# A change to a kernel

A Trainium2 kernel in raw Bass. Each change is traced through the code before it is run; then its result is given, and at the end why.

## The inputs

From the reference program:

~~~python
D_MODEL = 1024
BATCH = 1
SEQ = 256
DEPTH = 2
DEC_BATCH = 8
DEC_SEQ = 8
PAST_LEN = 2048
PAGE_SIZE = 128
N_A_LAYERS = DEPTH // 2
N_B_LAYERS = DEPTH - N_A_LAYERS
FFN_DIM = 2816
GDN_HEADS = 8
GDN_DK = 128
GDN_DV = 128
GDN_QK_DIM = GDN_HEADS * GDN_DK
GDN_V_DIM = GDN_HEADS * GDN_DV
GDN_CONV_DIM = 2 * GDN_QK_DIM + GDN_V_DIM
GDN_IN_DIM = GDN_CONV_DIM + GDN_V_DIM + 2 * GDN_HEADS
CONV_W = 4
GDN_CHUNK = 64
MLA_HEADS = 8
Q_LORA = 512
KV_LORA = 256
NOPE_DIM = 128
ROPE_DIM = 64
V_HEAD_DIM = 128
QK_HEAD_DIM = NOPE_DIM + ROPE_DIM
ROPE_THETA = 10000.0
Q_BLOCK = 128
EPS = 1e-6
kernel_name = "yoco_gdn_mla_macaron_decode_step"
~~~

The reference program's inputs, by name, type and shape:

~~~text
x_prompt: float32 [1, 256, 1024]
x_sample: float32 [8, 8, 1024]
state_gdn: float32 [1, 8, 8, 128, 128]
state_conv: float32 [1, 8, 3, 3072]
cache_ckv: float32 [160, 128, 256]
cache_kpe: float32 [160, 128, 64]
page_table: int32 [8, 16]
norm_pre: float32 [2, 3, 1024]
norm_post: float32 [2, 3, 1024]
ffn_in: float32 [2, 2, 1024, 5632]
ffn_out: float32 [2, 2, 2816, 1024]
gdn_w_in: float32 [1, 1024, 4112]
gdn_conv_w: float32 [1, 4, 3072]
gdn_dt_bias: float32 [1, 8]
gdn_a_log: float32 [1, 8]
gdn_norm: float32 [1, 128]
gdn_w_out: float32 [1, 1024, 1024]
mla_kvin_norm: float32 [1024]
mla_w_dkv: float32 [1024, 320]
mla_kv_norm: float32 [256]
mla_w_uk: float32 [256, 1024]
mla_w_uv: float32 [256, 1024]
mla_w_dq: float32 [1, 1024, 512]
mla_q_norm: float32 [1, 512]
mla_w_uq: float32 [1, 512, 1536]
mla_w_o: float32 [1, 1024, 1024]
~~~

## The kernel

This version passes the check below. Parts that the changes do not touch are left out, as marked.

~~~python
from contextlib import ExitStack
import numpy as np
import concourse.bass as bass
from concourse import mybir
from concourse.alu_op_type import AluOpType as ALU
ACT = mybir.ActivationFunctionType
AX = mybir.AxisListType
F32 = mybir.dt.float32
F32R = mybir.dt.float32r
I32 = mybir.dt.int32
P = 128
D_MODEL, SEQ, DEC_B, DEC_S = 1024, 256, 8, 8
FFN_DIM, HEADS, CONV_W = 2816, 8, 4
PAST, PAGE, KV_LORA, ROPE, NOPE, Q_LORA = 2048, 128, 256, 64, 128, 512
# ... lines 15 to 18 left out
CHUNK = 16 * P
# ... lines 20 to 22 left out
SEQ_PAGES = PAST // PAGE
# ... lines 24 to 27 left out
PARTS = [("ffn0", HT + HT // 2), ("gates", 1), ("qkv", 12), ("z", 4), ("gdn_out", 4), ("ffn1", HT + HT // 2),
         ("kv", 2), ("ffn2", HT + HT // 2), ("dq", 2), ("uq", 3), ("uk", 1), ("uv", 1), ("mla_out", 4),
         ("ffn3", HT + HT // 2)]
BASE, NCHUNK = {}, 0
for _name, _n in PARTS:
    BASE[_name] = NCHUNK
    NCHUNK += _n
CONSTS = [("ident", P), ("mask_p", P), ("mask_s", NSMP), ("level", NLEV * P), ("reset", TOK),
# ... lines 36 to 46 left out
def constants():
# ... lines 48 to 51 left out
    put("ident", np.eye(P, dtype=np.float32))
    put("mask_p", (j <= i).astype(np.float32))
    js, is_ = np.arange(NSMP)[:, None], np.arange(NSMP)[None, :]
    same = js // DEC_S == is_ // DEC_S
# ... lines 56 to 84 left out
def build(nc, io):
    ctx = ExitStack()
    with ctx:
        def sb(name, shape, dt=F32, where=ctx):
            return where.enter_context(nc.sbuf_tensor(name, shape, dt))
        def sem(name):
            return ctx.enter_context(nc.semaphore(name))
        raw = [sb(f"raw{i}", [P, CHUNK]) for i in range(2)]
# ... lines 93 to 112 left out
        ctok = sb("ctok", [P, 3, KV_LORA])
        pages = sb("pages", [1, NPAGES], I32)
        ident = con[:, 0:P]
# ... lines 116 to 131 left out
        AW = 27672
# ... lines 133 to 138 left out
        marena = sb("marena", [P, AW - H2 - 2 * 2 * HEADS * TOK], F32, s3)
# ... lines 140 to 142 left out
        bank = [psum[:, i, :] for i in range(8)]
# ... lines 144 to 147 left out
        raw_landed = [sem(f"raw_landed{i}") for i in range(2)]
        hi_ready, lo_ready, chunk_done = sem("hi_ready"), sem("lo_ready"), sem("chunk_done")
        con_landed, x_landed, ones_set = sem("con_landed"), sem("x_landed"), sem("ones_set")
        halfpost_set = sem("halfpost_set")
        y_done, y_copied, y_squared, y_summed = sem("y_done"), sem("y_copied"), sem("y_squared"), sem("y_summed")
        stat_done, ln_done, rpost_ready, rpre_ready = sem("stat_done"), sem("ln_done"), sem("rpost_ready"), sem("rpre_ready")
        y_scaled, y_copied_act = sem("y_scaled"), sem("y_copied_act")
        x_ready, x_squared, x_summed = sem("x_ready"), sem("x_squared"), sem("x_summed")
        h_hi_ready, h_lo_ready = sem("h_hi_ready"), sem("h_lo_ready")
        g_ready, u_ready, e_ready, d_ready = sem("g_ready"), sem("u_ready"), sem("e_ready"), sem("d_ready")
        rd_ready, gu_ready, hid_ready = sem("rd_ready"), sem("gu_ready"), sem("hid_ready")
        hid_hi_ready, hid_lo_ready = sem("hid_hi_ready"), sem("hid_lo_ready")
        out_done = sem("out_done")
        def load_chunk(sp, c0, pair=0):
            c = c0 + 2 * pair
            if c0 >= 2:
                sp.wait_ge(lo_ready, c - 1)
            sp.dma_start(raw[c0 % 2][:, :], io["wts"][bass.ds(c, 1), :, :].rearrange("a p n -> p (a n)")) \
              .then_inc(raw_landed[c0 % 2], 16)
        def split_hi(act, c0, pair=0):
# ... lines 168 to 172 left out
            act.activation(w_hi[c0 % 2][:, :], raw[c0 % 2][:, :], ACT.Copy).then_inc(hi_ready, 1)
        def split_lo(eng, c0, pair=0):
            if isinstance(pair, int) and c0 + 2 * pair >= NCHUNK:
                return
            eng.wait_ge(hi_ready, c0 + 2 * pair + 1)
            eng.wait_ge(lo_ready, c0 + 2 * pair)
            eng.tensor_tensor(w_lo[c0 % 2][:, :], raw[c0 % 2][:, :], w_hi[c0 % 2][:, :].bitcast(F32),
                              ALU.subtract).then_inc(lo_ready, 1)
        def wtile(w, c0, t, n=P):
            return w[c0 % 2][:, t * P:t * P + n]
        def dense_in(pe, c0, pair, N, K, outs, src_hi, src_lo):
            pe.wait_ge(hi_ready, c0 + 2 * pair + 1)
            for n in range(N):
# ... lines 186 to 188 left out
                if n == 0:
                    pe.wait_ge(lo_ready, c0 + 2 * pair + 1)
# ... lines 191 to 193 left out
        def dense_pair(pe, c0, outs0, outs1, first, stat_q):
            pe.wait_ge(hi_ready, c0 + 1)
            pe.wait_ge(lo_ready, c0 + 1)
# ... lines 197 to 219 left out
            pe.wait_ge(lo_ready, c0 + 2)
# ... lines 221 to 224 left out
        def dense_out(pe, c0, pair, srcs, start, stop, done_sem=None, taken=None):
            pe.wait_ge(hi_ready, c0 + 2 * pair + 1)
            pe.wait_ge(lo_ready, c0 + 2 * pair + 1)
            for m in range(KT):
# ... lines 229 to 231 left out
                for kk, (s_hi, s_lo) in enumerate(srcs):
                    pe.matmul(o, wtile(w_hi, c0, 2 * m + kk), s_hi, start=(start and kk == 0), stop=False)
                    pe.matmul(o, wtile(w_hi, c0, 2 * m + kk), s_lo, start=False, stop=False)
# ... lines 235 to 255 left out
        def post_dve_sum(dve, s, gcol, c1=None):
# ... lines 257 to 274 left out
            if c1 is not None:
                dve.wait_ge(raw_landed[c1 % 2], 16 * (c1 // 2 + 1))
                dve.wait_ge(chunk_done, c1 - 1)
                dve.tensor_copy(w_hi[c1 % 2][:, :], raw[c1 % 2][:, :]).then_inc(hi_ready, 1)
# ... lines 279 to 369 left out
        def ffn_pe(pe, f, stat_q=None, late=None):
# ... lines 371 to 391 left out
            def down(c0, k, pair=0, **kw):
                srcs = [(hid_hi[:, bass.ds(k + q, 1), :].rearrange("p a t -> p (a t)"),
                         hid_lo[:, bass.ds(k + q, 1), :].rearrange("p a t -> p (a t)")) for q in range(2)]
# ... lines 395 to 405 left out
        def ffn_act(act, f):
            c = BASE[f"ffn{f}"]
            def tile(i, c0, t, pair=0, j=0):
# ... lines 409 to 416 left out
                act.activation(hid_hi[:, bass.ds(t, 1), :].rearrange("p a t -> p (a t)"), f_h[i][:, :], ACT.Copy) \
# ... lines 418 to 428 left out
        def ffn_dve(dve, f):
            c = BASE[f"ffn{f}"]
            def tile(i, c0, t, pair=0):
# ... lines 432 to 439 left out
                one = lambda a: a[:, bass.ds(t, 1), :].rearrange("p a t -> p (a t)")
# ... lines 441 to 521 left out
        s0_landed, gate_copied = sem("s0_landed"), sem("gate_copied")
        gate_act, gate_dve, cols_t, cols_ready = sem("gate_act"), sem("gate_dve"), sem("cols_t"), sem("cols_ready")
        pre_ready, conv_first, conv_step, conv_exp = sem("pre_ready"), sem("conv_first"), sem("conv_step"), sem("conv_exp")
        silu_step, sig_ready, qkv_ready, pad_ready = sem("silu_step"), sem("sig_ready"), sem("qkv_ready"), sem("pad_ready")
        QK0 = 8
        zr_ready, z_ready = sem("zr_ready"), sem("z_ready")
        packed, pack_out = sem("packed"), sem("pack_out")
        qk_sq, qk_summed, qk_r, factor_wide, qk_normed = sem("qk_sq"), sem("qk_summed"), sem("qk_r"), sem("factor_wide"), sem("qk_normed")
        gr_done, eg_ready, dt_diff, dt_exp, dt_ready = sem("gr_done"), sem("eg_ready"), sem("dt_diff"), sem("dt_exp"), sem("dt_ready")
        kb_ready, lkqk_done, ltqt_ready = sem("kb_ready"), sem("lkqk_done"), sem("ltqt_ready")
        tk_done, tk_ready, qg_ready = sem("tk_done"), sem("tk_ready"), sem("qg_ready")
        lm_ready, x_done, x_taken, pq_ready = sem("lm_ready"), sem("x_done"), sem("x_taken"), sem("pq_ready")
        d_done, q_done, q_taken = sem("d_done"), sem("q_done"), sem("q_taken")
        e_pe, e_act, e_dve = sem("e_pe"), sem("e_act"), sem("e_dve")
        vx_ready, su_done, s0_decayed, s0_ready = sem("vx_ready"), sem("su_done"), sem("s0_decayed"), sem("s0_ready")
        st_out, sp_out = sem("st_out"), sem("sp_out")
        o_sq, o_r, o_step = sem("o_sq"), sem("o_r"), sem("o_step")
        ss_out, oh_ready, ol_ready = sem("ss_out"), sem("oh_ready"), sem("ol_ready")
        def gdn_in_pe(pe):
# ... lines 541 to 554 left out
            for k, r in enumerate([b_row, row(6), row(7), g_row]):
                for u, (t0, n) in enumerate(UT):
                    last = pe.matmul(bank[5][0:n, (k * 3 + u) * 8:(k * 3 + u) * 8 + 8], r[:, t0:t0 + n],
                                     ident[0:HEADS, 0:HEADS], start=True, stop=True)
# ... lines 559 to 566 left out
        def gdn_in_act(act):
# ... lines 568 to 587 left out
            def chunk(i, t, c0, pair):
                for n in range(2):
                    act.wait_ge(pre_ready, 2 * (t + n + 1))
                    act.wait_ge(qkv_ready, 2 * (t + n) + 2)
                    one = pre[:, bass.ds(t + n, 1), 0:CONVN].rearrange("p a n -> p (a n)")
                    w0 = par[:, bass.ds(POFF["conv"] + CONV_W * (t + n), 1)]
# ... lines 594 to 611 left out
        def gdn_in_dve(dve):
# ... lines 613 to 647 left out
            def front(i, t, c0, pair=0):
                dve.wait_ge(chunk_done, c0 + 2 * pair + 1)
                for n in range(2):
                    b = bank[2 * (c0 % 2) + n]
                    one = pre[:, bass.ds(t + n, 1), :].rearrange("p a n -> p (a n)")
# ... lines 653 to 657 left out
                for w in range(1, CONV_W):
                    for n in range(2):
# ... lines 660 to 663 left out
                        one = pre[:, bass.ds(t + n, 1), w:w + CONVN].rearrange("p a n -> p (a n)")
                        dve.scalar_tensor_tensor(out=cb[2 * i + n], in0=one,
                                                 scalar=par[:, bass.ds(POFF["conv"] + CONV_W * (t + n) + w, 1)],
                                                 in1=cb[2 * i + n], op0=ALU.mult, op1=ALU.add).then_inc(conv_step, 1)
            def silu(i, t):
                for n in range(2):
                    c, e = C_OFF[2 * i + n], E_OFF[2 * i + n]
                    dve.wait_ge(sig_ready, t + n + 1)
                    one = qkvz[:, bass.ds(t + n, 1), :].rearrange("p a n -> p (a n)")
# ... lines 673 to 703 left out
        def gdn_in_pool(pool):
# ... lines 705 to 714 left out
            pool.dma_start(io["conv_t"], arena[:, A_PACK:A_PACK + 24 * 27]).then_inc(pack_out, 16)
            pool.wait_ge(qkv_ready, QK0 + 48)
            pool.dma_start(at(A_PRE, G * DEC_B * P), io["s0"][0]).then_inc(s0_landed, 16)
# ... lines 718 to 721 left out
        def qk_pe(pe, z):
# ... lines 723 to 731 left out
            else:
                pe.wait_ge(qk_r, 1)
                for t in range(8 * (z - 2), 8 * (z - 2) + 8):
                    if t >= 3:
                        pe.wait_ge(qk_normed, t - 2)
                    elif t == 0:
                        pe.wait_ge(cols_ready, 2)
                    pe.matmul(bank[5 + t % 3][:, 0:TOK], ident[0:NQK, t:t + 1].to_broadcast([NQK, P]), q_row,
# ... lines 740 to 761 left out
        def core_pe(pe, g):
# ... lines 763 to 776 left out
            for i in range(G):
                pick = ident[0:HEADS, G * g + i:G * g + i + 1].to_broadcast([HEADS, P])
# ... lines 779 to 791 left out
            for u, (t0, n) in enumerate(UT):
                if u > 0:
                    pe.wait_ge(ltqt_ready, 6 * g + 2 * u)
                for i in range(G):
                    pe.transpose(bank[TKB[u][0]][0:n, i * P:(i + 1) * P], k(i, u), ident)
                for i in range(G):
                    last = pe.transpose(bank[TKB[u][1]][0:n, i * P:(i + 1) * P], v(i, u), ident)
# ... lines 799 to 807 left out
            def transpose_p(lv, u):
                n = UT[u][1]
                pe.wait_ge(pq_ready, pq_at(g, lv, u))
                for i in range(G):
                    last = pe.transpose(ebank(u)[:, i * n:(i + 1) * n], U(PM, i, u), ident[0:n, 0:n])
                last.then_inc(q_done, 1)
            for lv in range(NLEV + 1):
                for u in range(3):
                    n = UT[u][1]
                    if (lv, u) in SI:
# ... lines 818 to 820 left out
                        for i in range(G):
                            rhs = ident[0:n, 0:n] if lv == 0 else U(PM, i, u)
# ... lines 823 to 874 left out
            for i in range(G):
                last = pe.transpose(bank[7][0:NSMP, i * P:(i + 1) * P], VNT[:, i, :], ident)
# ... lines 877 to 890 left out
            for i in range(G):
# ... lines 892 to 897 left out
                if i == 2:
                    pe.wait_ge(o_r, g + 1)
                    pe.wait_ge(e_dve, NE_DVE * g + 6)
                    for n in range(G):
                        pe.matmul(bank[OWB[n]][:, 0:TOK], ident[0:G, n:n + 1].to_broadcast([G, P]), o_row,
# ... lines 903 to 910 left out
        def core_act(act, g):
# ... lines 912 to 919 left out
            for lv in range(1, NLEV + 1):
                for u in range(3):
                    t0, n = UT[u]
                    if (lv, u) in XI:
                        act.wait_ge(x_done, NST * g + SI[(lv, u)] + 1)
                        src = bank[3 * u][:, 0:512] if u < 2 else bank[6][0:NSMP, 0:G * NSMP]
                        act.activation(XM[0:n, :, t0:t0 + n], src.rearrange("p (h n) -> p h n", h=G), ACT.Copy) \
                           .then_inc(x_taken, 1)
                    if (lv - 1, u) in XI:
                        act.wait_ge(q_done, len(XS) * g + XI[(lv - 1, u)] + 1)
                        src = bank[3 * u + 2][:, 0:512] if u < 2 else bank[7][0:NSMP, G * NSMP:2 * G * NSMP]
                        act.activation(QM[0:n, :, t0:t0 + n], src.rearrange("p (h n) -> p h n", h=G), ACT.Copy) \
# ... lines 932 to 934 left out
            act.activation(NW1, e(0, P), ACT.Copy).then_inc(e_act, 1)
            act.wait_ge(e_pe, NE_PE * g + 3)
            act.activation(NQ(g)[:, :, 0, :], e(2, NSMP), ACT.Copy).then_inc(e_act, 1)
            act.wait_ge(e_pe, NE_PE * g + 4)
            act.activation(S1, e(3, P), ACT.Copy).then_inc(e_act, 1)
            act.wait_ge(e_pe, NE_PE * g + 6)
            act.activation(VNT, bank[6][:, :].rearrange("p (h w n) -> p h w n", h=G, w=2)[:, :, 0, :], ACT.Copy) \
# ... lines 942 to 980 left out
        def core_dve2(dve, g):
            for lv, u in STEPS:
# ... lines 983 to 987 left out
                if lv == 0:
                    idb = ident[0:n, 0:n].unsqueeze(1).to_broadcast([n, G, n])
# ... lines 990 to 1061 left out
        def core_pool(pool, g):
# ... lines 1063 to 1083 left out
            pool.dma_start(io["sgp"][g], at(G * P, G * P)).then_inc(sp_out, 16)
            pool.wait_ge(s0_ready, 2 * G * (g + 1))
            pool.dma_start(io["sgs"][g], at(A_PRE, G * DEC_B * P)).then_inc(ss_out, 16)
            if g + 1 < NG:
                pool.wait_ge(ss_out, 16 * (g + 1))
                pool.dma_start(at(A_PRE, G * DEC_B * P), io["s0"][g + 1]).then_inc(s0_landed, 16)
# ... lines 1090 to 1092 left out
        def gout_act(act):
# ... lines 1094 to 1096 left out
            for h in range(HEADS):
                act.activation(h_hi[:, h, :], y[:, h, :], ACT.Copy).then_inc(oh_ready, 1)
# ... lines 1099 to 1109 left out
        kv_taken, kv_sq, kv_sum, latent_r, kv_step, kv_rot, kv_ready = (sem(n) for n in (
            "kv_taken", "kv_sq", "kv_sum", "latent_r", "kv_step", "kv_rot", "kv_ready"))
        kv_out = sem("kv_out")
# ... lines 1113 to 1125 left out
        def kv_act(act):
# ... lines 1127 to 1136 left out
            rsqrt_act(act, bank[4][:, 0:TOK], STATS["ckv"], r_post[:, :], 1 / KV_LORA, latent_r)
# ... lines 1138 to 1154 left out
            for ct in range(2):
                dve.scalar_tensor_tensor(out=ckvT[:, ct, :], in0=ckvT[:, ct, :], scalar=pp("kvn", ct), in1=r_post[:, :],
                                         op0=ALU.mult, op1=ALU.mult).then_inc(kv_ready, 1)
            dve.wait_ge(kv_rot, 1)
            dve.tensor_tensor(kp_s, bank[5][0:ROPE, 0:TOK], cc("sin", TOK, ROPE), ALU.mult).then_inc(kv_step, 1)
            dve.wait_ge(kv_step, 2)
            dve.tensor_tensor(kpeT[:, :], kp_c, kp_s, ALU.add).then_inc(kv_ready, 1)
        def kv_pool(pool):
            pool.wait_ge(kv_ready, 3)
            pool.dma_start(io["ckv_t"], ckvT[:, :, :]).then_inc(kv_out, 16)
            pool.dma_start(io["kpe_t"], kpeT[:, :]).then_inc(kv_out, 16)
        NP = DEC_B // 2
        QP = 4
        NQT = SEQ_PAGES // QP
        NUN = NP * NQT
        HP = PAGE // 2
        PGW = 2 * P + HP
        UW = QP * 2 * PGW
        CW_ = QP * 2 * 2 * P
        NTS = 3
        qlat = marena[:, 0:16 * TOK].rearrange("p (c h t) -> p c h t", c=2, h=HEADS)
        o_ = 16 * TOK
        uoff = [h_plain[:, 0:UW], h_plain[:, UW:2 * UW], marena[:, o_:o_ + UW]]
# ... lines 1178 to 1184 stand in the diff
        RQ, RT = (BASE["uk"] + 1) % 2, BASE["uk"] % 2
        qpk = raw[RT][:, 0:3 * NP * P].rearrange("p (c b q) -> p c b q", c=3, b=NP)
        pts = raw[RQ][:, 0:QP * P].rearrange("p (g q) -> p g q", g=QP)
        ptn = raw[RQ][0:NSMP, 512:512 + NP * P].rearrange("p (b q) -> p b q", b=NP)
        osb = raw[RQ][:, 1024:1024 + KV_LORA]
        ps_ = [yflat[:, i * 256:(i + 1) * 256] for i in range(4)]
        pt_ = [yflat[:, 1024 + i * 256:1024 + (i + 1) * 256].rearrange("p (k q) -> p k q", k=2) for i in range(2)]
        pbuf = [yflat[:, 1536 + i * 512:1536 + (i + 1) * 512] for i in range(2)]
        pst = ssx
        sn = r_post[:, 0:NP * NSMP]
        oacc = [sqx[p][:, 0:KV_LORA] for p in range(NP)]
        ust = lambda i, j: lnv[:, 8 * i + j:8 * i + j + 1]
# ... lines 1197 to 1202 stand in the diff
             "qpe_ready", "uk_done", "qlat_ready", "ctok_ready"))
        (ps_done, ps_masked, ps_max, ps_exp, ps_norm, pt_done, pt_taken, po_done, po_hi, po_lo) = (sem(n) for n in (
            "ps_done", "ps_masked", "ps_max", "ps_exp", "ps_norm", "pt_done", "pt_taken", "po_done", "po_hi", "po_lo"))
        (q_packed, n_scores, n_stat, n_exp, n_tr, n_trt, n_pv, n_acc) = (sem(n) for n in (
            "q_packed", "new_scores", "new_stat", "new_exp", "new_transposed", "new_t_taken", "new_values",
            "new_acc"))
        (s_done, s_mx, s_exp, s_alpha, s_tr, s_trt, c_tr, c_dve, c_act, pv_page, s_l, s_o, s_nrm, s_ot, s_hi, s_lo) = (
            sem(n) for n in ("scores_done", "unit_max", "numerators", "unit_alpha", "num_transposed", "num_t_taken",
                             "page_transposed", "plain_dve", "plain_act", "values_page", "denominator", "values_merged",
                             "out_normed", "out_transposed", "out_hi", "out_lo"))
        qlat0_ready = sem("qlat0_ready")
        PU = [(h, qt) for h in range(HEADS) for qt in range(2)]
        def mla_q_pe(pe):
            c = BASE["dq"]
            dense_pair(pe, c, [bank[0][:, 0:TOK], bank[1][:, 0:TOK]], [bank[2][:, 0:TOK], bank[3][:, 0:TOK]], 5 * KT, 4)
            for u, (t0, n) in enumerate(UT):
                b = bank[6] if u < 2 else bank[7]
                for ct in range(2):
                    o = (u % 2) * 256 + ct * P
                    last = pe.transpose(b[0:n, o:o + P], ckvT[:, ct, t0:t0 + n], ident)
            last.then_inc(kv_rot, 1)
            pe.wait_ge(dq_taken, 1)
            keep_busy(pe, 4, 0)
# ... lines 1226 to 1237 left out
            c = BASE["uk"]
            pe.wait_ge(hi_ready, c + 1)
            pe.wait_ge(lo_ready, c + 1)
# ... lines 1241 to 1260 left out
        def mla_q_act(act):
# ... lines 1262 to 1271 left out
            for t in range(4):
                act.wait_ge(dq_n, t + 1)
                act.activation(ol_hi[:, 8 + t, :], qd[:, t, :], ACT.Copy).then_inc(qn_hi, 1)
            c = BASE["uq"]
            for half_ in range(2):
                act.wait_ge(chunk_done, c + 1 + half_)
                for n in range(4):
                    act.activation(ol_hi[:, 4 * half_ + n, :], bank[4 * half_ + n][:, 0:TOK], ACT.Copy).then_inc(qn_hi, 1)
                split_hi(act, c + 2 + half_)
            act.wait_ge(chunk_done, c + 3)
            for n in range(4):
                act.activation(y[:, n, :], bank[n][:, 0:TOK], ACT.Copy).then_inc(qp_taken, 1)
            split_hi(act, c + 4)
            for h in range(HEADS):
                act.wait_ge(uk_done, 2 * h + 1)
                act.activation(qlat[:, 0, h, :], bank[(2 * h + 4) % 8][:, 0:TOK], ACT.Copy).then_inc(qlat0_ready, 1)
        def mla_q_dve(dve):
# ... lines 1289 to 1305 left out
            dve.tensor_copy(ctok[0:NSMP, 2, :], bank[7][0:NSMP, 0:KV_LORA]).then_inc(ctok_ready, 1)
# ... lines 1307 to 1329 left out
            for h in range(HEADS):
                if h < HEADS - 1:
                    dve.wait_ge(uk_done, 2 * h + 2)
                else:
                    dve.wait_ge(chunk_done, BASE["uk"] + 1)
# ... lines 1335 to 1337 left out
                rows = slice(ROPE * q, ROPE * q + ROPE)
                dve.wait_ge(qp_step, 4 + n + 1)
                dve.tensor_tensor(qpe[:, h, :], y[rows, 4 + n, :], y[rows, n, :], ALU.add).then_inc(qpe_ready, 1)
        S_BANK, PS_BANK, PP_BANK, PO_BANK, T_BANK, V_BANK, C_BANK = 0, 2, 3, 3, 4, 5, (6, 7)
# ... lines 1342 to 1351 left out
        def p_numerators_pe(pe, m):
# ... lines 1353 to 1356 left out
            for kt in range(qt + 1):
                last = pe.transpose(bank[PP_BANK][:, kt * P:(kt + 1) * P], ps_[m % 4][:, kt * P:(kt + 1) * P], ident)
# ... lines 1359 to 1374 left out
        def p_transposed_act(act, m):
# ... lines 1376 to 1379 left out
            act.activation(pt_[m % 2][:, 0:qt + 1, :],
                           bank[PP_BANK][:, 0:(qt + 1) * P].rearrange("p (k q) -> p k q", k=qt + 1), ACT.Copy) \
               .then_inc(pt_taken, 1)
        def p_high_act(act, m):
            h, qt = PU[m]
            act.wait_ge(po_done, m + 1)
            act.activation(ol_hi[:, 2 * h:2 * h + 2, qt * P:(qt + 1) * P],
                           bank[PO_BANK][:, 0:2 * P].rearrange("p (c q) -> p c q", c=2), ACT.Copy).then_inc(po_hi, 1)
# ... lines 1388 to 1415 left out
        def new_scores_pe(pe):
            pe.wait_ge(q_packed, 4)
            ks = slice(SEQ, TOK)
            for p in range(NP):
                o = bank[V_BANK][:, p * NSMP:(p + 1) * NSMP]
# ... lines 1421 to 1424 left out
        def new_bank(p):
            return bank[PO_BANK if p < 2 else V_BANK][:, (p % 2) * KV_LORA:(p % 2 + 1) * KV_LORA]
        def new_values_pe(pe):
            pe.wait_ge(n_exp, NP)
            for p in range(NP):
                last = pe.transpose(bank[T_BANK][0:NSMP, p * P:(p + 1) * P], sn[:, p * NSMP:(p + 1) * NSMP], ident)
# ... lines 1431 to 1442 left out
        def new_transposed_act(act):
            act.wait_ge(n_tr, 1)
            act.wait_ge(lo_ready, BASE["uk"] + 2)
            act.activation(ptn, bank[T_BANK][0:NSMP, 0:NP * P].rearrange("p (b q) -> p b q", b=NP), ACT.Copy) \
               .then_inc(n_trt, 1)
        def new_mask_dve(dve):
            dve.wait_ge(n_scores, 1)
            dve.tensor_tensor(sn, bank[V_BANK][:, 0:NP * NSMP], cc("smask", NP * NSMP), ALU.add).then_inc(n_stat, 1)
# ... lines 1451 to 1458 left out
        def scores_pe(pe, i):
            p = i // NQT
            t = slot[i % NTS]
            pe.wait_ge(aland[i % NTS], 16 * QP * (i // NTS + 1))
            pe.wait_ge(bland[i % NTS], 16 * QP * (i // NTS + 1))
            if i >= 1:
                pe.wait_ge(s_exp, i)
            else:
                pe.wait_ge(q_packed, 4)
            o = [[bank[S_BANK + f][s * NSMP:(s + 1) * NSMP, 0:QP * HP].rearrange("p (g n) -> p g n", g=QP) for f in range(2)]
                 for s in range(2)]
            for w in range(2):
                for f in range(2):
                    for s in range(2):
                        pe.matmul(o[s][f], qpk[:, w, p, s * NSMP:(s + 1) * NSMP],
                                  t[:, :, s, w * P + f * HP:w * P + (f + 1) * HP], start=(w == 0), stop=False)
            for s, f in ((0, 0), (1, 1), (0, 1), (1, 0)):
                rows = slice(f * ROPE, (f + 1) * ROPE)
                last = pe.matmul(o[s][f], qpk[rows, 2, p, s * NSMP:(s + 1) * NSMP], t[rows, :, s, 2 * P:PGW],
                                 start=False, stop=True)
            last.then_inc(s_done, 1)
        def s_banks():
            return psum[:, S_BANK:S_BANK + 2, 0:QP * HP].rearrange("p f (g n) -> p f g n", g=QP)
        def numerators_pe(pe, i):
            pe.wait_ge(s_exp, i + 1)
            pe.wait_ge(s_trt, i) if i else pe.wait_ge(n_trt, 1)
# ... lines 1485 to 1520 stand in the diff
        def attention_pe(pe):
            pe.wait_ge(qlat_ready, 2 * 5)
            keep_busy(pe, 2, 4)
            pe.wait_ge(qlat_ready, 2 * HEADS)
            pe.wait_ge(qpe_ready, HEADS)
            p_scores_pe(pe, 0)
            for n in range(NUN):
                scores_pe(pe, n)
                if n == 0:
                    new_scores_pe(pe)
# ... lines 1531 to 1543 stand in the diff
                    p_values_pe(pe, n)
                    p_scores_pe(pe, n + 1)
                if n > 0 and n % NQT == 0:
                    outputs_pe(pe, n // NQT - 1)
            numerators_pe(pe, NUN - 1)
            p_numerators_pe(pe, NU - 1)
            values_pe(pe, NUN - 1)
            p_values_pe(pe, NU - 1)
            outputs_pe(pe, NP - 1)
        def attention_act(act):
            def numerators(i):
                act.wait_ge(s_mx, 3 * (i + 1))
                if i >= 2:
                    act.wait_ge(s_tr, i - 1)
                act.activation(pbuf[i % 2].rearrange("p (g f n) -> p f g n", g=QP, f=2), s_banks(), ACT.Exp, scale=SCALE,
                               bias=ust(i, 2), accum_out=ust(i, 3)) \
                   .then_inc(s_exp, 1)
                old = ust(i - 1, 1) if i % NQT else nst(0, i // NQT)
                act.activation(ust(i, 4), old, ACT.Exp, scale=SCALE, bias=ust(i, 2)).then_inc(s_alpha, 1)
            def transposed(i):
# ... lines 1564 to 1574 stand in the diff
                for c in range(2):
                    act.activation(olv(ol_hi, p, c), obank(c), ACT.Copy).then_inc(s_hi, 1)
            pack_act(act)
            for n in range(NUN):
                if n < NU - 1:
                    p_exp_act(act, n)
                if n == 0:
                    new_exp_act(act)
                else:
                    transposed(n - 1)
# ... lines 1585 to 1592 stand in the diff
                    p_high_act(act, n)
                else:
                    p_exp_act(act, n)
                if n > 0 and n % NQT == 0:
                    high(n // NQT - 1)
            transposed(NUN - 1)
            p_transposed_act(act, NU - 1)
            p_high_act(act, NU - 1)
            high(NP - 1)
            split_hi(act, BASE["uk"] + 2)
        def olv(a, p, c):
            t0 = SEQ + 2 * DEC_S * p
            return a[:, c:2 * HEADS:2, t0:t0 + 2 * DEC_S].rearrange("p h (s t) -> p s h t", s=2)
        def obank(c):
            return bank[C_BANK[0]][:, c * P:(c + 1) * P].rearrange("p (s h t) -> p s h t", s=2, h=HEADS)
        def attention_dve(dve):
            def row_max(i):
                dve.wait_ge(s_done, i + 1)
                dve.tensor_reduce(ust(i, 0), psum[:, S_BANK:S_BANK + 2, 0:QP * HP], AX.XY, ALU.max).then_inc(s_mx, 1)
                dve.wait_ge(s_mx, 3 * i + 1)
                old = ust(i - 1, 1) if i % NQT else nst(0, i // NQT)
# ... lines 1614 to 1625 stand in the diff
                if i % NQT:
                    dve.wait_ge(s_l, i)
                old = ust(i - 1, 5) if i % NQT else nst(2, p)
                dve.scalar_tensor_tensor(out=ust(i, 5), in0=old, scalar=ust(i, 4), in1=ust(i, 3), op0=ALU.mult, op1=ALU.add) \
                   .then_inc(s_l, 1)
                dve.wait_ge(pv_page, QP * (i + 1))
                dve.wait_ge(s_o, i) if i % NQT else dve.wait_ge(n_acc, NP)
                dve.scalar_tensor_tensor(out=oacc[p], in0=oacc[p], scalar=ust(i, 4), in1=bank[V_BANK][:, 0:KV_LORA],
                                         op0=ALU.mult, op1=ALU.add).then_inc(s_o, 1)
            def norm(p):
                i = NQT * p + NQT - 1
                dve.wait_ge(s_l, i + 1)
                dve.reciprocal(ust(i, 6), ust(i, 5)).then_inc(s_nrm, 1)
                dve.wait_ge(s_nrm, 2 * p + 1)
                dve.wait_ge(s_o, i + 1)
                if p:
                    dve.wait_ge(s_ot, p)
                dve.tensor_scalar(osb, oacc[p], ust(i, 6), None, ALU.mult).then_inc(s_nrm, 1)
            def low(p):
                for c in range(2):
                    dve.wait_ge(s_hi, 2 * p + 2)
                    dve.tensor_tensor(olv(ol_lo, p, c), obank(c), olv(ol_hi, p, c).bitcast(F32), ALU.subtract).then_inc(s_lo, 1)
            pack_dve(dve)
            split_lo(dve, BASE["uk"] + 1)
            for n in range(NUN):
                p_mask_dve(dve, n)
                if n < NU - 1:
                    p_norm_dve(dve, n)
# ... lines 1654 to 1665 stand in the diff
                    p_low_dve(dve, n)
                else:
                    p_norm_dve(dve, n)
                if n > 0 and n % NQT == 0:
                    low(n // NQT - 1)
            merge(NUN - 1)
            norm(NP - 1)
            p_low_dve(dve, NU - 1)
            low(NP - 1)
            split_lo(dve, BASE["uk"] + 2)
        def qpk_dst(c):
            return qpk[:, c, :, :].rearrange("p b (s h t) -> p (b s) h t", s=2, h=HEADS)
        def qlat_smp(c):
            return qlat[:, c, :, SEQ:TOK].rearrange("p h (b t) -> p b h t", b=DEC_B)
        def qpe_smp():
            return qpe[:, :, SEQ:TOK].rearrange("p h (b t) -> p b h t", b=DEC_B)
        def pack_pool(pool):
            pool.wait_ge(lo_ready, BASE["uk"] + 1)
            pool.wait_ge(chunk_done, BASE["uk"] + 1)
            pool.wait_ge(qlat0_ready, HEADS)
            pool.tensor_copy(qpk_dst(0), qlat_smp(0)).then_inc(q_packed, 1)
        def pack_dve(dve):
            dve.wait_ge(qlat_ready, 2 * HEADS)
            dve.tensor_copy(qpk_dst(1), qlat_smp(1)).then_inc(q_packed, 1)
            dve.wait_ge(qpe_ready, HEADS)
            dve.tensor_copy(qpk_dst(2)[0:ROPE], qpe_smp()).then_inc(q_packed, 1)
        def pack_act(act):
            act.wait_ge(lo_ready, BASE["uk"] + 1)
            act.wait_ge(qpe_ready, HEADS)
            act.activation(qpk_dst(2)[ROPE:P], qpe_smp(), ACT.Copy).then_inc(q_packed, 1)
        def page_of(eng, b, n):
            return eng.value_load(pages[0:1, SEQ_PAGES * b + n:SEQ_PAGES * b + n + 1], min_val=0, max_val=io["n_phys"] - 1)
# ... lines 1698 to 1708 stand in the diff
            pe.wait_ge(lo_ready, c + 1)
            pe.wait_ge(s_lo, 2 * NP)
            pe.wait_ge(po_lo, NU)
            for h in range(HEADS):
                o = bank[h][:, 0:TOK]
                for ct in range(2):
                    t = 2 * h + ct
                    pe.matmul(o, wtile(w_hi, c, t), ol_hi[:, t, :], start=(ct == 0), stop=False)
                    pe.matmul(o, wtile(w_hi, c, t), ol_lo[:, t, :], start=False, stop=False)
                    last = pe.matmul(o, wtile(w_lo, c, t), ol_hi[:, t, :], start=False, stop=(ct == 1))
                last.then_inc(uk_done if h < HEADS - 1 else chunk_done, 1)
        def uv_act(act):
            for h in range(HEADS):
                if h < HEADS - 1:
                    act.wait_ge(uk_done, 2 * HEADS - 1 + h + 1)
                else:
                    act.wait_ge(chunk_done, BASE["uv"] + 1)
                act.activation(h_hi[:, h, :], bank[h][:, 0:TOK], ACT.Copy).then_inc(oh_ready, 1)
            split_hi(act, BASE["uv"] + 2)
        def uv_dve(dve):
            for h in range(HEADS):
                dve.wait_ge(oh_ready, HEADS + h + 1)
                dve.tensor_tensor(h_lo[:, h, :], bank[h][:, 0:TOK], h_hi[:, h, :].bitcast(F32), ALU.subtract).then_inc(ol_ready, 1)
# ... lines 1732 to 1743 left out
            post_act(act, s, c_last, gcol)
            rsqrt_act(act, bank[0][:, 0:TOK], STATS[f"post{s}"], r_post[:, :], 1 / D_MODEL, rpost_ready)
        def rpre_act(act, p):
            st = STATS[f"pre{p}"]
            rsqrt_act(act, bank[4][:, 0:TOK], st, r_pre[:, :], 1 / D_MODEL, rpre_ready)
        block = ctx.enter_context(nc.Block())
        @block.sync
        def _(sp):
            sp.dma_start(x[:, :, :], io["x_t"]).then_inc(x_landed, 16)
            sp.dma_start(par[:, :], io["params"]).then_inc(x_landed, 16)
            load_chunk(sp, 0)
            load_chunk(sp, 1)
            sp.dma_start(con[:, :], io["consts"]).then_inc(con_landed, 16)
            sp.dma_start(pages[:, :], io["page_table"]).then_inc(con_landed, 16)
            with sp.Fori(0, (BASE["uk"] - 1) // 2) as j:
                for i in range(2):
                    load_chunk(sp, 2 + i, j)
            sp.wait_ge(con_landed, 32)
            sp.wait_ge(chunk_done, BASE["dq"] + 2)
            load_pages(sp, 0, aland, 0)
            load_pages(sp, 0, aland, 1)
            load_chunk(sp, BASE["uk"] + 1)
            sp.wait_ge(qn_hi, 4)
# ... lines 1767 to 1774 stand in the diff
            load_chunk(sp, BASE["uk"] + 3)
            load_chunk(sp, BASE["uk"] + 4)
            c = BASE["uk"] + 5
            with sp.Fori(0, (NCHUNK - c) // 2) as j:
                for i in range(2):
                    load_chunk(sp, c + i, j)
            for m in range(0, KT, 2):
                sp.wait_ge(x_ready, 5 * KT + m + 2)
                sp.dma_start(io["y_t"][:, m:m + 2, :], x[:, m:m + 2, :]).then_inc(out_done, 16)
            sp.wait_ge(out_done, 16 * (KT // 2))
        @block.gpsimd
        def _(pool):
            pool.memset(ones[:, :], 1.0).then_inc(ones_set, 1)
            pool.memset(epsc[:, :], EPS).then_inc(ones_set, 1)
            pool.memset(onec[:, :], 1.0).then_inc(ones_set, 1)
            ffn_pool(pool, 0)
            pool.wait_ge(chunk_done, BASE["gates"])
            pool.dma_start(arena[:, A_HIST:A_HIST + 24 * DEC_B * 3], io["hist"]).then_inc(s0_landed, 16)
            gdn_in_pool(pool)
            for g in range(NG):
                core_pool(pool, g)
            ffn_pool(pool, 1)
            kv_pool(pool)
            ffn_pool(pool, 2)
            pool.wait_ge(con_landed, 32)
            pool.wait_ge(chunk_done, BASE["dq"] + 2)
            load_pages(pool, 1, bland, 0)
            load_pages(pool, 1, bland, 1)
            pool.wait_ge(qn_hi, 4)
# ... lines 1804 to 1811 stand in the diff
            pool.wait_ge(pack_out, 16)
            pool.wait_ge(kv_out, 32)
        @block.scalar
        def _(act):
            nc.scalar.preload_act_table_set("natural_log_exp_and_others")
            act.wait_ge(x_landed, 32)
            first_pre_act(act)
            act.wait_ge(ones_set, 3)
            rpre_act(act, 0)
            ffn_act(act, 0)
            stage_act(act, 0, BASE["gates"] - 1, half(0))
            pre_act(act, 1, 1, gpre(1), q=1)
            rpre_act(act, 1)
            gdn_in_act(act)
            for g in range(NG):
                core_act(act, g)
            gout_act(act)
            out_act_splits(act, "gdn_out")
            stage_act(act, 1, BASE["ffn1"] - 1, full(1))
            pre_act(act, 2, 2, gpre(2), q=2)
            rpre_act(act, 2)
            ffn_act(act, 1)
            stage_act(act, 2, BASE["kv"] - 1, half(2))
# ... lines 1835 to 1926 left out
def pack_weights(i):
# ... lines 1928 to 1941 left out
    kv[:, 0:KV_LORA + ROPE] = i["mla_w_dkv"]
# ... lines 1943 to 1947 left out
    uk = i["mla_w_uk"].reshape(2, P, HEADS, NOPE)
    out["uk"] = uk.transpose(3, 2, 0, 1).reshape(1, P, 16, P)
# ... lines 1950 to 1963 left out
    put("onorm", col(i["gdn_norm"][0]))
    put("conv", i["gdn_conv_w"][0].reshape(CONV_W, 24, P).transpose(2, 1, 0).reshape(P, -1))
    put("dt", i["gdn_dt_bias"][0][:, None])
    put("alog", i["gdn_a_log"][0][:, None])
    return out
def kernel(**inputs):
    import concourse.bacc as bacc
    from concourse.bass_utils import run_bass_kernel_spmd
    i = {k: np.asarray(v) for k, v in inputs.items()}
    feature_major = lambda a: np.ascontiguousarray(a.T.reshape(-1, P, a.shape[0]).transpose(1, 0, 2))
    xs = np.concatenate([i["x_prompt"].reshape(SEQ, D_MODEL), i["x_sample"].reshape(NSMP, D_MODEL)])
    arrays = {
        "x_t": feature_major(xs),
        "wts": pack_weights(i),
        "params": pack_params(i),
        "consts": constants(),
        "hist": i["state_conv"][0].transpose(2, 0, 1).reshape(24, P, DEC_B, 3).transpose(1, 0, 2, 3).reshape(P, -1),
        "s0": i["state_gdn"][0].reshape(DEC_B, 2, 4, P, P).transpose(1, 3, 2, 0, 4).reshape(2, P, -1),
    }
    n_phys = i["cache_ckv"].shape[0]
    cache_t = np.zeros((n_phys, P, 2 * P + PAGE // 2), np.float32)
    cache_t[:, :, 0:2 * P] = i["cache_ckv"].reshape(n_phys, PAGE, 2, P).transpose(0, 3, 2, 1).reshape(n_phys, P, 2 * P)
    for f in range(2):
# ... lines 1987 to 1992 stand in the diff
    io = {n: nc.dram_tensor(n, a.shape, mybir.dt.from_np(a.dtype), kind="ExternalInput").ap() for n, a in arrays.items()}
    io["n_phys"] = n_phys
    outs = {"ckv_t": (P, 2, TOK), "kpe_t": (ROPE, TOK), "y_t": (P, KT, TOK), "conv_t": (P, 24 * 27), "sgp": (2, P, 4 * P), "sgs": (2, P, 4 * DEC_B * P)}
    for n, shape in outs.items():
        io[n] = nc.dram_tensor(n, shape, F32, kind="ExternalOutput").ap()
    build(nc, io)
    r = run_bass_kernel_spmd(nc, [arrays], core_ids=[0]).results[0]
    y_t = r["y_t"].transpose(2, 1, 0).reshape(TOK, D_MODEL)
    conv = r["conv_t"].reshape(P, 24, 9, 3).transpose(2, 3, 1, 0).reshape(9, 3, 24 * P)
    sgp = r["sgp"].reshape(2, P, 4, P).transpose(0, 2, 1, 3).reshape(1, 1, HEADS, P, P)
    sgs = r["sgs"].reshape(2, P, 4, DEC_B, P).transpose(3, 0, 2, 1, 4).reshape(1, DEC_B, HEADS, P, P)
    ckv = r["ckv_t"].transpose(2, 1, 0).reshape(TOK, KV_LORA)
    kpe = r["kpe_t"].T
    new = lambda a: (a[:SEQ].reshape(1, SEQ, -1), a[SEQ:].reshape(DEC_B, DEC_S, -1))
    (yp, ys), (cp, cs), (kp, ks) = new(y_t), new(ckv), new(kpe)
    return yp, ys, sgp, conv[None, 0:1], cp, kp, sgs, conv[None, 1:], cs, ks
~~~

## The check

Each version is built for the chip and then run in the instruction-level simulator with its race detector on. The run must end, and the outputs must be finite and agree with the reference within bounds. A version can fail by a data race, a semaphore race, a deadlock, NaN or inf, wrong values, a read of memory that it has not written, or a refusal by the build. The simulator fills memory that was never written with NaN and refuses most reads of bytes that still belong to an earlier tile. The race detector takes semaphore waits and drains, with what follows from them, as order. Queue order serves between TensorE's matmuls and transposes, except in the row-tile case below; on another engine it does not order a compute instruction's write after an earlier compute instruction's read, whatever the distance. It also counts as data races, when nothing orders them, two engines on one PSUM bank and 32-partition quadrant, reads included; two matmuls from different row tiles of one tiling mode into one bank and quadrant; and two Pool instructions in which different Q7 cores both read or both write the same 16 partitions, the cores being counted from each operand's start partition. A wait on an engine's compute instruction covers its earlier compute instructions. Most reads of SBUF or PSUM bytes last written under another tensor's name are refused, padding included.

## Change 1, to the kernel above

~~~diff
--- before.py
+++ after.py
@@ -1178,7 +1178,10 @@
         slot = [u.rearrange("p (g s n) -> p g s n", g=QP, s=2) for u in uoff]
         qd = marena[:, o_:o_ + 4 * TOK].rearrange("p (t n) -> p t n", t=4)
         o_ += UW
-        plain = marena[:, o_:o_ + CW_].rearrange("p (g s c) -> p g s c", g=QP, s=2)
+        plain_a = marena[:, o_:o_ + CW_ // 2].rearrange("p (g c) -> p g c", g=QP)
+        plain_b = [[raw[BASE["uk"] % 2][:, 1536 + g * KV_LORA:1536 + (g + 1) * KV_LORA] for g in range(2)]
+                   + [raw[(BASE["uk"] + 1) % 2][:, 1280 + g * KV_LORA:1280 + (g + 1) * KV_LORA] for g in range(2)],
+                   [marena[:, o_ + CW_ // 2 + g * KV_LORA:o_ + CW_ // 2 + (g + 1) * KV_LORA] for g in range(QP)]]
         o_ += CW_
         qpe = marena[0:ROPE, o_:o_ + HEADS * TOK].rearrange("p (h t) -> p h t", h=HEADS)
         assert 2 * UW <= H2 and o_ + HEADS * TOK <= AW - H2 - 2 * 2 * HEADS * TOK
@@ -1197,6 +1200,8 @@
         nst = lambda j, p=0, n=1: lnv[:, 128 + 4 * j + p:128 + 4 * j + p + n]
         aland = [sem(f"aland{i}") for i in range(NTS)]
         bland = [sem(f"bland{i}") for i in range(NTS)]
+        spland = [sem(f"spland{i}") for i in range(2)]
+        ppland = [sem(f"ppland{i}") for i in range(2)]
         (dq_taken, dq_sq, dq_sum, dq_n, qn_hi, qn_lo, qp_taken, qp_rot, qp_step, qpe_ready, uk_done,
          qlat_ready, ctok_ready) = (sem(n) for n in (
              "dq_taken", "dq_sq", "dq_sum", "dq_n", "qn_hi", "qn_lo", "qp_taken", "qp_rot", "qp_step",
@@ -1485,36 +1490,32 @@
             for g in range(QP):
                 last = pe.transpose(bank[T_BANK][:, g * P:(g + 1) * P], pbuf[i % 2][:, g * P:(g + 1) * P], ident)
             last.then_inc(s_tr, 1)
-        def page_plain_pe(pe, i, g):
-            if g == 0:
-                pe.wait_ge(c_dve, 2 * i) if i else None
-                if i and i % NQT == 1 and i > NQT:
-                    pe.wait_ge(s_lo, 2 * (i // NQT))
-            elif g == 1:
-                pe.wait_ge(c_act, 2 * i) if i else None
-            elif g == 2:
-                pe.wait_ge(c_dve, 2 * i + 1)
-            else:
-                pe.wait_ge(c_act, 2 * i + 1)
-            for s in range(2):
+        def page_plain_pe(pe, i, j):
+            if i:
+                pe.wait_ge(c_act if j else c_dve, i)
+            if j == 0 and i % NQT == 1 and i > NQT:
+                pe.wait_ge(s_lo, 2 * (i // NQT))
+            for g in range(2):
                 for w in range(2):
-                    o = (2 * s + w) * P
-                    last = pe.transpose(bank[C_BANK[g % 2]][:, o:o + P], slot[i % NTS][:, g, s, w * P:(w + 1) * P], ident)
+                    o = (2 * g + w) * P
+                    last = pe.transpose(bank[C_BANK[j]][:, o:o + P], slot[i % NTS][:, 2 * j + g, 0, w * P:(w + 1) * P], ident)
             last.then_inc(c_tr, 1)
         def values_pe(pe, i):
             pe.wait_ge(s_trt, i + 1)
-            pe.wait_ge(c_dve, 2 * (i + 1))
-            pe.wait_ge(c_act, 2 * (i + 1))
+            pe.wait_ge(c_dve, i + 1)
+            pe.wait_ge(c_act, i + 1)
+            pe.wait_ge(spland[i % 2], 16 * 2 * (i // 2 + 1))
+            pe.wait_ge(ppland[i % 2], 16 * 2 * (i // 2 + 1))
             pe.wait_ge(s_o, i) if i else pe.wait_ge(n_acc, NP)
             for g in range(QP):
                 for s in range(2):
                     rows = slice(s * NSMP, (s + 1) * NSMP)
-                    last = pe.matmul(bank[V_BANK][rows, 0:KV_LORA], pts[:, g, rows], plain[:, g, s, :],
+                    last = pe.matmul(bank[V_BANK][rows, 0:KV_LORA], pts[:, g, rows], plain_b[i % 2][g] if s else plain_a[:, g, :],
                                      start=(g == 0), stop=(g == QP - 1))
                 last.then_inc(pv_page, 1)
         def outputs_pe(pe, p):
             pe.wait_ge(s_nrm, 2 * (p + 1))
-            pe.wait_ge(c_dve, min(2 * NUN, 2 * (NQT * (p + 1) + 1)))
+            pe.wait_ge(c_dve, min(NUN, NQT * (p + 1) + 1))
             for ct in range(2):
                 last = pe.transpose(bank[C_BANK[0]][:, ct * P:(ct + 1) * P], osb[:, ct * P:(ct + 1) * P], ident)
             last.then_inc(s_ot, 1)
@@ -1531,13 +1532,11 @@
                 else:
                     numerators_pe(pe, n - 1)
                 page_plain_pe(pe, n, 0)
-                page_plain_pe(pe, n, 1)
                 if n < NU - 1:
                     p_numerators_pe(pe, n)
                 if n > 0:
                     values_pe(pe, n - 1)
-                page_plain_pe(pe, n, 2)
-                page_plain_pe(pe, n, 3)
+                page_plain_pe(pe, n, 1)
                 if n == 0:
                     new_values_pe(pe)
                 if n < NU - 1:
@@ -1564,11 +1563,11 @@
                 act.wait_ge(s_tr, i + 1)
                 act.wait_ge(pv_page, QP * i) if i else act.wait_ge(lo_ready, BASE["uk"] + 2)
                 act.activation(pts, bank[T_BANK][:, :].rearrange("p (g q) -> p g q", g=QP), ACT.Copy).then_inc(s_trt, 1)
-            def copy_plain(i, g):
-                act.wait_ge(c_tr, QP * i + g + 1)
+            def copy_plain(i):
+                act.wait_ge(c_tr, 2 * i + 2)
                 if i:
-                    act.wait_ge(pv_page, QP * (i - 1) + g + 1)
-                act.activation(plain[:, g, :, :], bank[C_BANK[g % 2]][:, :].rearrange("p (s c) -> p s c", s=2), ACT.Copy) \
+                    act.wait_ge(pv_page, QP * i)
+                act.activation(plain_a[:, 2:4, :], bank[C_BANK[1]][:, :].rearrange("p (g c) -> p g c", g=2), ACT.Copy) \
                    .then_inc(c_act, 1)
             def high(p):
                 act.wait_ge(s_ot, p + 1)
@@ -1585,8 +1584,7 @@
                 numerators(n)
                 if n < NU - 1:
                     p_transposed_act(act, n)
-                copy_plain(n, 1)
-                copy_plain(n, 3)
+                copy_plain(n)
                 if n == 0:
                     new_transposed_act(act)
                 if n < NU - 1:
@@ -1614,12 +1612,11 @@
                 dve.tensor_tensor(ust(i, 1), ust(i, 0), old, ALU.max).then_inc(s_mx, 1)
                 dve.wait_ge(s_mx, 3 * i + 2)
                 dve.tensor_scalar(ust(i, 2), ust(i, 1), -SCALE, None, ALU.mult).then_inc(s_mx, 1)
-            def copy_plain(i, g):
-                dve.wait_ge(c_tr, QP * i + g + 1)
+            def copy_plain(i):
+                dve.wait_ge(c_tr, 2 * i + 1)
                 if i:
-                    dve.wait_ge(pv_page, QP * (i - 1) + g + 1)
-                dve.tensor_copy(plain[:, g, :, :], bank[C_BANK[g % 2]][:, :].rearrange("p (s c) -> p s c", s=2)) \
-                   .then_inc(c_dve, 1)
+                    dve.wait_ge(pv_page, QP * (i - 1) + 2)
+                dve.tensor_copy(plain_a[:, 0:2, :], bank[C_BANK[0]][:, :].rearrange("p (g c) -> p g c", g=2)).then_inc(c_dve, 1)
             def merge(i):
                 p = i // NQT
                 dve.wait_ge(s_alpha, i + 1)
@@ -1654,12 +1651,11 @@
                 if n == 0:
                     new_mask_dve(dve)
                 row_max(n)
-                copy_plain(n, 0)
+                copy_plain(n)
                 if n > 0:
                     merge(n - 1)
                     if n % NQT == 0:
                         norm(n // NQT - 1)
-                copy_plain(n, 2)
                 if n == 0:
                     new_acc_dve(dve)
                 if n < NU - 1:
@@ -1698,11 +1694,21 @@
         def load_pages(eng, s, land, i):
             p, q = i // NQT, i % NQT
             if i >= NTS:
-                eng.wait_ge(c_tr, QP * (i - NTS + 1))
+                eng.wait_ge(c_tr, 2 * (i - NTS + 1))
             for g in range(QP):
                 n = page_of(eng, 2 * p + s, QP * q + g)
                 eng.dma_start(slot[i % NTS][:, g, s, :], io["cache_t"][bass.ds(n, 1), :, :].rearrange("a p n -> p (a n)")) \
                    .then_inc(land[i % NTS], 16)
+        def load_plain(eng, f, land, i):
+            p, q = i // NQT, i % NQT
+            if i >= 2:
+                eng.wait_ge(pv_page, QP * (i - 1))
+            elif i == 0:
+                eng.wait_ge(lo_ready, BASE["uk"] + 1 + f)
+            for g in (2 * f, 2 * f + 1):
+                n = page_of(eng, 2 * p + 1, QP * q + g)
+                eng.dma_start(plain_b[i % 2][g], io["cache_c"][bass.ds(n, 1), :, :].rearrange("a p c -> p (a c)")) \
+                   .then_inc(land[i % 2], 16)
         def uv_pe(pe):
             c = BASE["uv"]
             pe.wait_ge(hi_ready, c + 1)
@@ -1767,8 +1773,12 @@
             sp.wait_ge(qn_lo, 4)
             for i in range(2, NUN):
                 load_pages(sp, 0, aland, i)
+                load_plain(sp, 0, spland, i - 2)
+            for i in range(NUN - 2, NUN):
+                load_plain(sp, 0, spland, i)
             sp.wait_ge(n_scores, 1)
             sp.wait_ge(s_done, NUN)
+            sp.wait_ge(pv_page, QP * (NUN - 1))
             load_chunk(sp, BASE["uk"] + 2)
             sp.wait_ge(pv_page, QP * NUN)
             sp.wait_ge(s_ot, NP)
@@ -1804,8 +1814,12 @@
             pool.wait_ge(qn_lo, 4)
             load_pages(pool, 1, bland, 2)
             pack_pool(pool)
+            load_plain(pool, 1, ppland, 0)
             for i in range(NTS, NUN):
                 load_pages(pool, 1, bland, i)
+                load_plain(pool, 1, ppland, i - 2)
+            for i in range(NUN - 2, NUN):
+                load_plain(pool, 1, ppland, i)
             ffn_pool(pool, 3)
             pool.wait_ge(ss_out, 16 * NG)
             pool.wait_ge(sp_out, 16 * NG)
@@ -1987,6 +2001,7 @@
         cache_t[:, f * ROPE:(f + 1) * ROPE, 2 * P:] = \
             i["cache_kpe"][:, f * (PAGE // 2):(f + 1) * (PAGE // 2), :].transpose(0, 2, 1)
     arrays["cache_t"] = cache_t
+    arrays["cache_c"] = i["cache_ckv"]
     arrays["page_table"] = i["page_table"].reshape(1, NPAGES)
     arrays = {n: np.ascontiguousarray(a) for n, a in arrays.items()}
     nc = bacc.Bacc("TRN2", target_bir_lowering=False, num_devices=1)
~~~

### Trace

1. The diff in order:
 - `plain` (`CW_` floats) becomes `plain_a` (first half of that marena range, 4 pages by 256) and `plain_b`, two sets: set 0 in the raw buffers, set 1 in the second half.
 - New semaphores `spland[2]` and `ppland[2]`.
 - `page_plain_pe`: two calls per unit instead of four, only s=0, banks 6 and 7; `c_tr`, `c_dve`, `c_act` are recounted.
 - `values_pe`: new waits; moving operand `plain_b` for s=1. `outputs_pe`: `c_dve` recounted.
 - `attention_pe`: call order. ACT and DVE: one `copy_plain` each per unit.
 - `load_pages`: `c_tr` recounted. New `load_plain` on SP (f=0) and Pool (f=1).
 - SP gains a `pv_page` wait before chunk uk+2. New input `cache_c`.

2. Byte ranges. NP=4, QP=4, NQT=16/4=4, NUN=16, CW_=2048. The part counts give BASE uk=127 with HT=22 (FFN_DIM/128), so RT=1, RQ=0; the argument holds for either parity. raw[RT]: qpk takes 0:1536 and `plain_b[0][0..1]` takes 1536:2048, which ends exactly at CHUNK=2048. raw[RQ]: pts 0:512, ptn 512:1024, osb 1024:1280, `plain_b[0][2..3]` 1280:1792. Set 1 takes 1024 floats at `o_ + 1024`, ending at `o_ + 2048`, where qpe starts. qd lies in slot 2's range (1280 < UW=2560). No overlap, and marena does not grow.

3. Values. `cache_t` was built by `reshape(n_phys, PAGE, 2, P).transpose(0, 3, 2, 1)`, so transposing its block w gives tokens on partitions and feature w*128+f. `cache_c[n]` holds token by feature directly, 128 by 256. load_plain uses page `2 * p + 1`, which is s=1, with `QP * q + g`, as load_pages does. For s=0, the transposes put page 2j+g at column (2g+w)*128 of bank 6+j; the copies view this as (g c) and write `plain_a[:, 0:2]` and `[:, 2:4]`. Same numbers, same order. Shapes are [128, 2, 256] on both sides, fp32, one bank. The DMA is plain fp32 HBM to SBUF, legal on SP and Pool. `io` is built from `arrays`, so `cache_c` exists.

4. `c_tr` counts. Unit i gives 2i+1 (bank 6) and 2i+2 (bank 7). DVE waits `2 * i + 1`, ACT `2 * i + 2`. The next write of bank 6 waits `c_dve >= i` and of bank 7 `c_act >= i`, one increment per unit. For i=1: one copy each, of unit 0. For i=15: 15. Reads of each bank precede its overwrite.

5. Does bank 6 survive its other use? At n=4, outputs_pe(0) waits `c_dve >= min(16, 5)`, the DVE copy of unit 4, before writing bank 6. page_plain(5,0) then waits `s_lo >= 2`, both low(0) reads, and each low waited on both high reads. At n=13 the value is 6. outputs_pe(3) waits 16. At n=0 no wait exists, but scores_pe(0) needs `q_packed` 4, and pack_pool waits `qlat0_ready` 8, so ACT's uk reads of bank 6 are over; the DVE reads are covered by `qlat_ready` 16. Closed.

6. plain_a reuse. DVE writes pages 0 and 1 of unit i after `pv_page >= 4(i-1)+2`, that is, after pages 0 and 1 of values(i-1). ACT writes pages 2 and 3 after `4i`. Both cover the PE reads. values_pe(i) waits `c_dve` and `c_act` at i+1.

7. Slots. load_pages(i) refills a slot after `c_tr >= 2 * (i - 2)`: i=3 gives 2, both calls of unit 0; i=15 gives 26, all of unit 12. The s=1 half is now read only by scores_pe. Is that read covered? scores_pe(i-3) is earlier on TensorE than page_plain(i-3, 1), and a wait on an instruction covers its earlier ones. The Trainium skill's TensorE page also states that matmuls complete in program order. Closed.

8. First write of set 0. SP waits `lo_ready >= 128` (f=0), Pool `129` (f=1). split_lo of chunk 127 reads raw[RT] and raises lo_ready to 128; it had waited on hi_ready, so the hi split's read is over too. Chunk 128 lies in raw[RQ], and its split_lo in attention_dve gives 129. The byte ranges are disjoint from pts, ptn, osb and qpk, and the tensor name is still raw.

9. First write of set 1: load_plain(1) has no wait of its own. Is it ordered after older users of those marena bytes? On SP and Pool it is issued at trip i=3, after load_pages(3), which waits `c_tr >= 2`. That PE instruction follows waits on qlat_ready, qpe_ready and all four q_packed, thus late DVE, ACT and Pool work. The old plain's first writer waited on `c_tr` in the same way. Within marena no named range overlaps set 1. Closed by `eng.wait_ge(c_tr, 2 * (i - NTS + 1))`.

10. Landing semaphores. Each unit sends two DMAs of 16 on one engine's semaphore; values_pe waits 32*(i//2+1), the full count of both. Can unit i+2 contribute early? load_plain(i+2) waits `pv_page >= 4(i+1)`, the end of values(i), whose PE had already waited. So no increments of two units mix. The Trainium skill's DMA page warns that two in-flight DMAs sharing a semaphore make an intermediate count meaningless; only the full sum is used here. The same wait orders the overwrite after the reads. One semaphore per engine keeps SP and Pool apart.

11. Deadlock, first trips. n=0: PE does scores(0), new_scores, page_plain(0,0), p_numerators(0), page_plain(0,1), new_values. DVE copy(0) needs c_tr 1, ACT copy(0) needs 2; neither needs values. ACT's new_transposed comes after and needs new_values_pe's transposes and `lo_ready` at 129. SP issues load_plain(0) right after load_pages(2), Pool right after pack_pool; chunk 128's lo split follows pack_dve and does not depend on either queue's later items. Progress.

12. Middle trip n=6. PE page_plain(6,0) needs copy(5) by DVE. values(5) needs s_trt 6, from ACT's transposed(5), placed before numerators(6); both copies of unit 5; s_o 5, from merge(4) in DVE trip 5; and plain 5. Plain 5 is issued at SP trip 7 after load_pages(7), which needs c_tr 10 (unit 4), and itself needs pv_page 16 (values 3). Both are past. DVE copy(6) waits pv_page 22, within values(5), and merge(5) stands after it in DVE order, which values(5) does not need. ACT copy(6) waits pv_page 24 and c_tr 14; page_plain(6,1) needs only c_act 6. No cycle.

13. Last trips. After the loop, load_plain(14) waits 52 and load_plain(15) waits 56, on both queues; values(13) ends at 56 in trip n=14. At n=15 values(14) gives 60. SP then passes `pv_page >= 60` and loads chunk 129 into raw[RT]: unit 14 is the last user of set 0, so its reads are done, and s_done 16 covers qpk. Chunk 130 goes to raw[RQ] after pv_page 64 and s_ot 4, covering Pool's set 0 half, pts and osb. Unit 15 is in marena. Pool's ffn_pool(3) comes after the last load only.

14. Resources: four more semaphores. The printed declarations count to about 156 with them, though left-out lines may add some. Each queue makes 96 value_loads instead of 64, each used at once; allocation is the builder's. Matmul operands keep K=128 and 64 output rows per s, with 256 columns in one bank, as before.

15. Nothing open remains. The riskiest new access is load_plain's unguarded unit 1 write into marena, closed by load_pages(3)'s `c_tr` wait; next is set 0 in raw against the chunk loads, closed by `sp.wait_ge(pv_page, QP * (NUN - 1))`. The forecast is a pass.

Verdict before the run: it passes the check (chance of passing: 88 in 100).

### Result

The version passed the check. It also gave the right result on a Trainium2 chip.

## Why change 1 passed

A near version failed with a data race:

~~~text
RaceCondition: Single-core race (core 0)
WRITE(raw1) without proper synchronization with prior op WRITE(raw1) that updates spland1 to 240, but this WRITE only waited on spland1 >= 224. Both are SDMA packets (numbered per (queue, engine) ring, over the whole run, in the order their producers registered them): prior is packets on HWDGE queue of SP (qSPDynamicHW) engines 0,1,2,3,4,5,6,7,8,9,10,11,12,13,14,15 (#227 on engine 0); current is packets on HWDGE queue of SP (qSPDynamicHW) engines 0,1,2,3,4,5,6,7,8,9,10,11,12,13,14,15 (#229 on engine 0): same ring (engine 0), but no packet from #227 up to (not including) #229 carries DMB or WB, [cut]
[cut]
~~~

From that version to this one:

~~~diff
--- before.py
+++ after.py
@@ -1180,7 +1180,7 @@
         o_ += UW
         plain_a = marena[:, o_:o_ + CW_ // 2].rearrange("p (g c) -> p g c", g=QP)
-        plain_b = [[marena[:, o_ + CW_ // 2 + g * KV_LORA:o_ + CW_ // 2 + (g + 1) * KV_LORA] for g in range(QP)],
-                   [raw[BASE["uk"] % 2][:, 1536 + g * KV_LORA:1536 + (g + 1) * KV_LORA] for g in range(2)]
-                   + [raw[(BASE["uk"] + 1) % 2][:, 1280 + g * KV_LORA:1280 + (g + 1) * KV_LORA] for g in range(2)]]
+        plain_b = [[raw[BASE["uk"] % 2][:, 1536 + g * KV_LORA:1536 + (g + 1) * KV_LORA] for g in range(2)]
+                   + [raw[(BASE["uk"] + 1) % 2][:, 1280 + g * KV_LORA:1280 + (g + 1) * KV_LORA] for g in range(2)],
+                   [marena[:, o_ + CW_ // 2 + g * KV_LORA:o_ + CW_ // 2 + (g + 1) * KV_LORA] for g in range(QP)]]
         o_ += CW_
         qpe = marena[0:ROPE, o_:o_ + HEADS * TOK].rearrange("p (h t) -> p h t", h=HEADS)
@@ -1704,5 +1704,5 @@
             if i >= 2:
                 eng.wait_ge(pv_page, QP * (i - 1))
-            elif i == 1:
+            elif i == 0:
                 eng.wait_ge(lo_ready, BASE["uk"] + 1 + f)
             for g in (2 * f, 2 * f + 1):
@@ -1779,4 +1779,5 @@
             sp.wait_ge(n_scores, 1)
             sp.wait_ge(s_done, NUN)
+            sp.wait_ge(pv_page, QP * (NUN - 1))
             load_chunk(sp, BASE["uk"] + 2)
             sp.wait_ge(pv_page, QP * NUN)
@@ -1813,6 +1814,6 @@
             pool.wait_ge(qn_lo, 4)
             load_pages(pool, 1, bland, 2)
+            pack_pool(pool)
             load_plain(pool, 1, ppland, 0)
-            pack_pool(pool)
             for i in range(NTS, NUN):
                 load_pages(pool, 1, bland, i)
~~~

The place that could most easily break is the hand-back of raw[RT] (`raw1`; uk = 127) to the weight stream. Set 0 holds even units, so its last user is unit 14. `sp.wait_ge(pv_page, QP * (NUN - 1))` waits for 60, the end of values(14), which had itself waited for `spland[0]` at 16·2·8 = 256. Unit 14's loads have therefore landed and been read before `load_chunk(sp, BASE["uk"] + 2)` writes all of raw[RT].

The near version put odd units in raw and lacked that wait. The strongest orderings SP had were load_plain(15)'s `pv_page` at 56, the end of values(13), and `s_done` at 16, from scores(15), which stands on TensorE after values(13) and before values(14); both imply only `spland1` >= 224. Unit 15's first page raises it to 240: exactly the message's numbers. The message names `raw1` and SP's queue; the later write is chunk uk+2, the only write of those bytes that SP issues after unit 15's first page and before its wait for `pv_page` at 64.

The rule comes from the message and the Trainium skill's DMA page: two DMAs on one queue do not complete in order, so on SP's queue, where both write the same bytes, a wait that implies the first one has fully landed is needed. By the code both lines matter. The wait for 60 with odd units in raw would leave unit 15 uncovered, and the swap without the wait would leave unit 14 uncovered (neither run).

The trace in hindsight. The forecast was right. Step 13 decided it: `At n=15 values(14) gives 60`, so unit 14, the last user of set 0, is finished before chunk 129 overwrites raw[RT]. Step 10 supplies the other half, the full count of 32 per unit on each landing semaphore. The recount gives 127 for uk, 156 printed semaphores and 96 value_loads per queue. The pass settles for the simulator the doubts about the marena write of unit 1 in step 9 and about register allocation in step 14. Steps 11 and 12 followed the printed waits, while the bodies of several prompt-attention functions are left out.

To carry over. When DMA double buffers are laid in space that a later DMA refills, find the last unit that uses that space by parity, and check that the refill's wait implies that unit's full landing count and its last read, even when both DMAs are issued from the same queue.
